# A change to a kernel

A Trainium2 kernel in Tile. Each change is traced through the code before it is run; then its result is given, and at the end why.

## The inputs

From the reference program:

~~~python
D_MODEL = 2048
BATCH = 1
SEQ = 512
DEPTH = 2
SSM_WIDTH = D_MODEL // 2
SSM_GROUP = 16
SSM_GROUPS = SSM_WIDTH // SSM_GROUP
SSM_STATE = 64
ATTN_WIDTH = D_MODEL - SSM_WIDTH
HEAD_DIM = 64
ATTN_HEADS = ATTN_WIDTH // (2 * HEAD_DIM)
MIX_WIDTH = SSM_WIDTH + ATTN_WIDTH
IN_WIDTH = 2 * SSM_WIDTH + 4 * ATTN_WIDTH
ROPE_THETA = 10000.0
Q_BLOCK = 128
NORM_EPS = 1e-6
DT_MIN = 1e-3
DT_MAX = 1e-1
kernel_name = "hybrid_s5_diffattn_adaln_trunk"
~~~

The reference program's inputs, by name, type and shape:

~~~text
x: float32 [1, 512, 2048]
c: float32 [1, 2048]
positions: int32 [1, 512]
norm_g: float32 [2, 2048]
w_ada: float32 [2, 2048, 6144]
b_ada: float32 [2, 6144]
w_in: float32 [2, 2048, 6144]
w_out: float32 [2, 2048, 2048]
ssm_a_re: float32 [2, 64, 64]
ssm_a_im: float32 [2, 64, 64]
ssm_b_re: float32 [2, 64, 64, 16]
ssm_b_im: float32 [2, 64, 64, 16]
ssm_c_re: float32 [2, 64, 16, 64]
ssm_c_im: float32 [2, 64, 16, 64]
ssm_d: float32 [2, 64, 16]
ssm_log_step: float32 [2, 64]
w_glu: float32 [2, 1024, 2048]
b_glu: float32 [2, 2048]
lam_q1: float32 [2, 64]
lam_k1: float32 [2, 64]
lam_q2: float32 [2, 64]
lam_k2: float32 [2, 64]
sub_g: float32 [2, 128]
final_g: float32 [2048]
~~~

## The kernel

This version passes the check below. Parts that the changes do not touch are left out, as marked.

~~~python
import math
from contextlib import ExitStack
import numpy as np
import concourse.bass as bass
import concourse.tile as tile
from concourse import mybir
from concourse._compat import with_exitstack
F32 = mybir.dt.float32
F32R = mybir.dt.float32r
BF16 = mybir.dt.bfloat16
I32 = mybir.dt.int32
AF = mybir.ActivationFunctionType
ALU = mybir.AluOpType
AX = mybir.AxisListType
DEPTH = 2
D = 2048
S = 512
P = 128
KT = D // P
NG = 64
EPS = 1e-6
NEG = -1.0e30
MAGIC = 12582912.0
PP_NG = 0
PP_BA = PP_NG + DEPTH * 16
PP_BG = PP_BA + DEPTH * 32
PP_SG = PP_BG + DEPTH * 16
PP_C = PP_SG + DEPTH
PP_ARE = PP_C + 16
PP_AIM = PP_ARE + DEPTH * NG
PP_W = PP_AIM + DEPTH * NG
CS_ID = 0
CS_MASK = CS_ID + P
CS_INVF = CS_MASK + P
CS_SG1 = CS_INVF + 1
CS_SG2 = CS_SG1 + 1
CS_SGR = CS_SG2 + 1
CS_TAP = CS_SGR + 1
CS_W = CS_TAP + P
UL = 32 + 16 + 48 + 16 + 32
NR = 2
NH = 4
SHARED = 8192
SIDE = 2560
WARM = 80
def idle(n):
    for _ in range(3 * n):
        yield
class Prog:
    def __init__(self, ctx, tc, io):
# ... lines 51 to 53 left out
        sp = ctx.enter_context(tc.tile_pool(name="sb", bufs=1))
        pp = ctx.enter_context(tc.tile_pool(name="ps", bufs=1, space=bass.MemoryType.PSUM))
        dp = ctx.enter_context(tc.tile_pool(name="dr", bufs=1, space=bass.MemoryType.DRAM))
        self.sp = sp
        self.hth = sp.tile([P, KT, S], F32R, name="hth")
        self.htl = sp.tile([P, KT, S], F32R, name="htl")
        self.hi = [sp.tile([P, 1024], F32R, name=f"hi{i}") for i in range(NH)]
        self.lo = [sp.tile([P, 1024], F32R, name=f"lo{i}") for i in range(NH)]
        self.TOT = 52992 - 2 * KT * S - 2 * NH * 1024 - SHARED - SIDE
        self.sb = sp.tile([P, self.TOT], F32, name="sb")
        self.top = 0
        self.bank = [pp.tile([P, 512], F32, name=f"bk{i}") for i in range(8)]
        self.sc = self.bank[5:7]
        self.uD = [dp.tile([1024, 512], F32, name=f"uD{i}") for i in range(DEPTH)]
        self.yD = [dp.tile([NG, P, 64], F32, name=f"yD{i}") for i in range(DEPTH)]
        self.kD = [dp.tile([112 + NG * 2048], F32, name=f"kD{i}") for i in range(DEPTH)]
        self.vD = [dp.tile([S, 1024], F32, name=f"vD{i}") for i in range(DEPTH)]
        self.yaD = [dp.tile([8, P, 512], F32, name=f"yaD{i}") for i in range(DEPTH)]
        self.xD = dp.tile([S, D], F32, name="xD")
        self.zD = [dp.tile([8, P, 512], F32, name=f"zD{i}") for i in range(DEPTH)]
        self.csD = dp.tile([2, 32, 512], F32, name="csD")
# ... lines 75 to 77 left out
        self.steps = 0
        self.raw = [self.alloc(1024) for _ in range(NR)]
        self.raw_at, self.raw_used = {}, {}
        self.n_dma = self.n_split = self.n_done = 0
        self.n_units = DEPTH * UL
    def alloc(self, n):
        a = self.top
        self.top += n
        assert self.top <= self.TOT, (self.top, self.TOT)
        return a
    def v(self, off, n):
        return self.sb[:, off:off + n]
    def shared(self, n, dt, name):
        return self.sp.tile([P, n], dt, name=name, tag="shared")
    def side(self, dt, name):
        self.sd = self.sp.tile([P, SIDE], dt, name=name, tag="side")
    def v2(self, off, n):
        return self.sd[:, off:off + n]
    def act(self, out, in_, func, **kw):
        self.nc.scalar.activation(out=out, in_=in_, func=func, **kw)
    def tt(self, out, a, b, op):
        self.nc.vector.tensor_tensor(out=out, in0=a, in1=b, op=op)
    def ts(self, out, a, s1, op0, s2=None, op1=None):
        if op1 is None:
            self.nc.vector.tensor_scalar(out=out, in0=a, scalar1=s1, scalar2=None, op0=op0)
        else:
            self.nc.vector.tensor_scalar(out=out, in0=a, scalar1=s1, scalar2=s2, op0=op0, op1=op1)
    def stt(self, out, a, s, b, op0, op1):
        self.nc.vector.scalar_tensor_tensor(out=out, in0=a, scalar=s, in1=b, op0=op0, op1=op1)
    def dma(self, out, in_):
        self.nc.gpsimd.dma_start(out=out, in_=in_)
    def mm(self, out, l, r, a, z):
        return self.nc.tensor.matmul(out, lhsT=l, rhs=r, start=a, stop=z)
    def mm3(self, ps, lh, ll, rh, rl, first, last):
        self.mm(ps, lh, rh, first, False)
        self.mm(ps, lh, rl, False, False)
        self.mm(ps, ll, rh, False, last)
    def tr(self, out, in_):
        return self.nc.tensor.transpose(out, in_, self.ident)
    def exp_acc(self, out, x, t, w):
        k, r, p = t
        M = ALU.mult
        A = ALU.add
# ... lines 121 to 137 left out
    def sincos(self, co, si, x, t):
        n, z, s, c, q = t
        M = ALU.mult
        A = ALU.add
# ... lines 142 to 171 left out
    def rsqrt(self, y, x, t):
        for _ in self.rsqrt_ops(y, x, t):
            pass
    def rsqrt_ops(self, y, x, t):
        M = ALU.mult
# ... lines 177 to 190 left out
    def cmul(self, orr, oi, ar, ai, br, bi, t):
        M = ALU.mult
        self.tt(orr, ar, br, M)
        self.tt(t, ai, bi, M)
        self.tt(orr, orr, t, ALU.subtract)
        yield from idle(1)
        self.tt(oi, ar, bi, M)
        self.tt(t, ai, br, M)
        self.tt(oi, oi, t, ALU.add)
    def step(self, pe=None, evac=None, units=1, first=False):
        self.steps += 1
        if first:
            self._evacs()
        due = [f for n, f in self.deferred if n <= self.steps]
# ... lines 205 to 217 left out
    def _evacs(self):
        evacs, self.evacs = self.evacs, []
        for f in evacs:
            f()
    def spawn(self, prio, g, early=False):
        if not early:
            next(g)
        self.bg.append((prio, g))
        self.bg.sort(key=lambda e: e[0])
    def busy(self, g):
        return any(e[1] is g for e in self.bg)
    def _phase(self):
        for e in list(self.bg):
            try:
                next(e[1])
            except StopIteration:
                self.bg.remove(e)
    def later(self, n, f):
        self.deferred.append((self.steps + n, f))
    def drain(self, g):
        while self.busy(g):
            self.step(units=0)
    def raw_of(self, u):
        return self.raw_at.get(u, self.raw[u % NR])
    def stream_ahead(self, most=99):
        nc = self.nc
        while True:
            moved = False
            u = self.n_dma
            if u < self.n_units and self.raw_used.get(self.raw_of(u), -1) < self.n_split:
                self.raw_used[self.raw_of(u)] = u
                nc.sync.dma_start(out=self.v(self.raw_of(u), 1024), in_=self.io["w"][u])
                self.n_dma += 1
                moved = True
            if most and self.n_split < self.n_dma and self.n_split < self.n_done + NH:
                most -= 1
                u = self.n_split
                raw = self.v(self.raw_of(u), 1024)
                h = self.hi[u % NH]
                self.act(h, raw, AF.Copy)
                self.tt(self.lo[u % NH], raw, h.bitcast(F32), ALU.subtract)
                self.n_split += 1
                moved = True
            if not moved:
                return
    def unit(self, u):
        assert self.n_done <= u < self.n_split, (self.n_done, u, self.n_split)
        return self.hi[u % NH], self.lo[u % NH]
class Names:
    pass
def build(ctx, tc, io):
    q = Prog(ctx, tc, io)
    nc = q.nc
    M, A, SUB = ALU.mult, ALU.add, ALU.subtract
    v = q.v
    bank = q.bank
    hth, htl = q.hth, q.htl
    cst = q.alloc(CS_W)
    par = q.alloc(PP_W)
    q.ident = v(cst + CS_ID, P)
    idm = v(q.alloc(128), 128).bitcast(BF16)
    idb, maskb = idm[:, 0:P], idm[:, P:]
    ones = v(q.alloc(P), P)
    cos_o, sin_o = q.alloc(512), q.alloc(512)
    COS, SIN = v(cos_o, 512), v(sin_o, 512)
    cs_o = q.alloc(16)
    mod_o = [(q.alloc(16), q.alloc(16)) for _ in range(DEPTH)]
    lam_o = q.alloc(DEPTH)
    sgl_o = q.alloc(DEPTH)
    bgh_o = q.alloc(DEPTH * 8)
    small_o = q.alloc(64)
    aRaw = [q.alloc(1024) for _ in range(2)]
    aAcc = q.alloc(512)
    R5 = q.alloc(4416)
    RA = q.top
    RAN = q.TOT - q.top
    v2 = q.v2
    def pc(col, n=1):
        return v(par + col, n)
    def cc(col, n=1):
        return v(cst + col, n)
    def layout(base, limit, **sizes):
        r = Names()
        o = base
        for name, (count, n) in sizes.items():
            got = []
            for _ in range(count):
                got.append(o)
                o += n
            setattr(r, name, got if count > 1 else got[0])
        assert o <= base + limit, (o - base, limit)
        return r
    ra = layout(RA, RAN, x=(2, 512), za=(2, 512), v=(1, 512), p0=(1, 768), p1=(1, 1024),
                wt0=(1, 384), wt1=(1, 512), of=(1, 512), sw=(1, 512), sm=(2, 32))
    ra.p, ra.wt = [ra.p0, ra.p1], [ra.wt0, ra.wt1]
    qa_o, kb_o, kl_o = [0, 512], [1024, 1536], 2048
    s5 = layout(R5, 4416, U=(2, 512), BE=(2, 384), K=(2, 128), D=(2, 128), PR=(1, 512),
                PI=(1, 512), GR=(1, 512), GI=(1, 512), A8=(1, 64))
    s5.g1, s5.g2 = s5.GR, s5.GI
    s5.run = (((v2, 0, 0, 7), (v2, 2048, 7, 1)), ((v, ra.of, 0, 7), (v2, 2192, 7, 1)))
    s5.A, s5.T = ra.p[0], ra.wt[0] - 128
    s5.tab = [RA + 2048 + 64 * i for i in range(24)]
    s5.tw = RA + 3584
    sh = layout(0, SHARED, X=(1, NG * 65), A=(1, 1024), B=(2, 1024))
    gl = layout(R5, 4416, gate=(1, D), g=(2, 512), zs=(2, 512))
    yst_o = [RA + 2048 + 512 * i for i in range(8)]
    no = layout(RA, RAN, xn=(3, D), ssq=(4, 8), t=(4, 4))
    no.hf, no.ot = [0, 512], [1024, 1536]
    ut_o = no.ot
    fg_o = no.xn[2]
    vst_o = [no.xn[0] + 512 * i for i in range(4)]
    ada_o = [RA, RA + 1024]
    nc.sync.dma_start(out=v(cst, CS_W), in_=io["cst"])
    nc.sync.dma_start(out=v(par, PP_W), in_=io["par"])
    xt = [q.shared(4 * D, F32, "x0")]
    q.side(F32, "sd0")
    def xv(st, c0=0, n=D):
        return xt[0][:, st * D + c0:st * D + c0 + n]
    x_in = io["x"]
    for st in range(4):
        nc.sync.dma_start(out=xv(st), in_=x_in[st * P:(st + 1) * P, :])
    nc.vector.memset(ones, 1.0)
    nc.vector.tensor_copy(out=idb, in_=cc(CS_ID, P))
    nc.vector.tensor_copy(out=maskb, in_=cc(CS_MASK, P))
    t16 = v(small_o, 16)
    q.act(t16, pc(PP_C, 16), AF.Tanh, scale=0.5)
    q.stt(v(cs_o, 16), t16, 1.0, pc(PP_C, 16), A, M)
    q.ts(v(cs_o, 16), v(cs_o, 16), 0.5, M)
    def setup_gen():
        yield from idle(6)
        tw = [v(RA + 128 * i, 128) for i in range(10)]
        posi = v(RA + 1280, 128).bitcast(I32)
        for b in range(4):
            q.dma(posi[b * 32:(b + 1) * 32, :], io["positions"][0, b * 128:(b + 1) * 128].partition_broadcast(32))
        lv = v(RA + 1408, DEPTH * 256)
        q.dma(lv, io["lam"].partition_broadcast(P))
        yield from idle(2)
        nc.vector.tensor_copy(out=tw[0], in_=posi)
        q.ts(tw[0], tw[0], cc(CS_INVF), M)
        yield from idle(1)
        yield from q.sincos(tw[6], tw[7], tw[0], tw[1:6])
        yield from idle(1)
        for b in range(4):
            for i, w in enumerate((tw[6], tw[7])):
                q.dma(q.csD[i, :, b * 128:(b + 1) * 128], w[b * 32:(b + 1) * 32, :])
        yield from idle(2)
        for b in range(4):
            for i, w in enumerate((COS, SIN)):
                q.dma(w[b * 32:(b + 1) * 32, :], q.csD[i])
        lv4 = lv.rearrange("p (l f d) -> p l f d", l=DEPTH, f=4)
        lp = v(RA + 128, DEPTH * 128)
        lp4 = lp.rearrange("p (l f d) -> p l f d", l=DEPTH, f=2)
        q.tt(lp4, lv4[:, :, 0:2, :], lv4[:, :, 2:4, :], M)
        ls = v(small_o + 16, 2 * DEPTH)
        nc.vector.tensor_reduce(out=ls, in_=lp.rearrange("p (a d) -> p a d", d=64), axis=AX.X, op=A)
        le = v(small_o + 20, 2 * DEPTH)
        yield from q.exp_acc(le, ls, [v(small_o + 24 + 4 * i, 4) for i in range(3)], 4)
        for l in range(DEPTH):
            li = 0.8 - 0.6 * math.exp(-0.3 * l)
            q.tt(v(lam_o + l, 1), v(small_o + 20 + 2 * l, 1), v(small_o + 21 + 2 * l, 1), SUB)
            q.ts(v(lam_o + l, 1), v(lam_o + l, 1), li, A, -1.0, M)
            q.ts(v(sgl_o + l, 1), pc(PP_SG + l), 0.5 * (1.0 - li), M)
            q.ts(v(bgh_o + 8 * l, 8), pc(PP_BG + 16 * l + 8, 8), 0.5, M)
        zz = v(RA + 1024, 112)
        nc.vector.memset(zz[0:1, :], 0.0)
        for l in range(DEPTH):
            q.dma(q.kD[l][0:112].unsqueeze(0), zz[0:1, :])
        yield from idle(2)
        q.ts(SIN, SIN, cc(CS_SGR), M)
    def ada_acc(raw, h, acc=None, first=False):
        for k in range(2):
            kk = 2 * h + k
            t = raw[:, 512 * k:512 * k + 512]
            a = v(aAcc, 512) if acc is None else acc[k]
            if kk == 0 or first:
                q.ts(a, t, v(cs_o + kk, 1), M)
            else:
                q.stt(a, t, v(cs_o + kk, 1), a, M, A)
    def ada_sum(c):
        b = bank[4]
        if c < 8:
            for k in range(4):
                q.mm(b[:, k:k + 1], v(aAcc + P * k, P), ones[:, 0:1], True, True)
        else:
            q.mm(b, ones, v(aAcc, 512), True, True)
    def ada_out(l, c):
        b = bank[4]
        if c < 8:
            k0 = 4 * (c % 4)
            f_o, s_o = mod_o[l]
            bb = pc(PP_BA + 32 * l + 16 * (c // 4) + k0, 4)
            if c < 4:
                q.tt(v(s_o + k0, 4), b[:, 0:4], bb, A)
            else:
                q.tt(v(f_o + k0, 4), b[:, 0:4], bb, A)
                q.stt(v(f_o + k0, 4), v(f_o + k0, 4), 1.0, pc(PP_NG + 16 * l + k0, 4), A, M)
        else:
            g0 = gl.gate + (c - 8) * 512
            q.tt(v(g0, 512), b, v(g0, 512), A)
    def ada_gen(l, chunks, ring, per, gate=False, late=0):
        units = [(c, h) for c in chunks for h in range(8)]
        def load(i):
            if i < len(units):
                c, h = units[i]
                nc.sync.dma_start(out=v(ring[i % len(ring)], 1024), in_=io["wada"][l, c, h])
        if gate:
            q.dma(v(gl.gate, D), io["bgate"][l].partition_broadcast(P))
        for i in range(len(ring)):
            load(i)
        yield
        yield
        yield
        def acc(i, n):
            for k in range(i, i + n):
                ada_acc(v(ring[k % len(ring)], 1024), units[k][1])
                load(k + len(ring))
        i = 0
        while i < len(units):
            c, h = units[i]
            n = per if isinstance(per, int) else per[i // 8]
# ... lines 438 to 447 left out
            if h + n == 8:
                if i == len(units):
                    yield from idle(late)
                yield
# ... lines 452 to 458 left out
    def norm_ops(st, ncol):
        y, xx, t = (v(no.t[i] + st, 1) for i in range(3))
        nc.vector.tensor_reduce(out=xx, in_=v(no.ssq[st], ncol), axis=AX.X, op=A)
        yield
        q.ts(xx, xx, 1.0 / D, M, EPS, A)
        yield
        yield from q.rsqrt_ops(y, xx, t)
    def norm_stats(st, ncol):
        for _ in norm_ops(st, ncol):
            pass
        return v(no.t[0] + st, 1)
    woven = [iter(())]
    def hb_norm(st):
        q.act(v(no.xn[st % 3], D), xv(st), AF.Copy, scale=v(no.t[0] + st, 1))
    TB = (7, 0, 1, 4)
    def hb_trans(xn, tb):
        for kb in range(4):
            for k in range(4):
                q.tr(bank[tb[kb]][:, k * P:(k + 1) * P], xn[:, (4 * kb + k) * P:(4 * kb + k + 1) * P])
    def hb_scale(l, kbs=range(4)):
        f_o, s_o = mod_o[l]
        for kb in kbs:
            for k in range(4):
                kk = 4 * kb + k
                t, x = v2(512 * kb + k * P, P), bank[TB[kb]][:, k * P:(k + 1) * P]
                if kb % 2 == 0:
                    q.act(t, x, AF.Identity, scale=v(f_o + kk, 1), bias=v(s_o + kk, 1))
                else:
                    q.ts(t, x, v(f_o + kk, 1), M, v(s_o + kk, 1), A)
                    next(woven[0], 0)
    def hb_split(st, kbs=(0, 2, 1, 3)):
        for kb in kbs:
            dh = hth[:, 4 * kb:4 * kb + 4, st * P:(st + 1) * P]
            dl = htl[:, 4 * kb:4 * kb + 4, st * P:(st + 1) * P]
            hf3 = v2(512 * kb, 512).rearrange("p (k s) -> p k s", k=4)
            q.act(dh, hf3, AF.Copy)
            q.tt(dl, hf3, dh.bitcast(F32), SUB)
            next(woven[0], 0)
    S5 = [Names() for _ in range(DEPTH)]
    for o in S5:
        o.d = o.u = o.r = o.v = 0
        o.done = o.read = False
    def s5_load_be(l, j, lo):
        q.dma(v(s5.BE[j % 2], 384), io["be"][l, j, :, lo:lo + 384])
    def s5_load_u(l, j):
        src = q.uD[l][j * P:(j + 1) * P, :].rearrange("(g q) (s c) -> (q s) g c", q=16, c=64)
        q.dma(v(s5.U[j % 2], 512).rearrange("p (g c) -> p g c", c=64), src)
    def tab3(o):
        return v(o, 512).rearrange("p (g t) -> p g t", t=8)
    def s5_prep(l):
        T = [v(x, 64) for x in s5.tab]
        are, aim = pc(PP_ARE + NG * l, NG), pc(PP_AIM + NG * l, NG)
        lst, step, xr, th, er, co, si = T[0:7]
        q.dma(lst, io["lstep"][l].partition_broadcast(P))
# ... lines 513 to 521 left out
        PR, PI, GR, GI, TW = (tab3(x) for x in (s5.PR, s5.PI, s5.GR, s5.GI, s5.tw))
# ... lines 523 to 528 left out
        q.tt(den, den, t0, A)
        nc.vector.reciprocal(out=den, in_=den)
        yield from idle(1)
        q.tt(fr, nr, are, M)
# ... lines 533 to 539 left out
        yield from idle(1)
        nc.vector.tensor_copy(out=PR[:, :, 0], in_=a1r)
        nc.vector.tensor_copy(out=PI[:, :, 0], in_=a1i)
        for n in (1, 2, 4):
            ar = PR[:, :, n - 1].unsqueeze(2).to_broadcast([P, NG, n])
            ai = PI[:, :, n - 1].unsqueeze(2).to_broadcast([P, NG, n])
            yield from q.cmul(PR[:, :, n:2 * n], PI[:, :, n:2 * n], ar, ai, PR[:, :, 0:n], PI[:, :, 0:n], TW[:, :, 0:n])
            yield from idle(1)
        nc.vector.tensor_copy(out=GR[:, :, 0], in_=fr)
        nc.vector.tensor_copy(out=GI[:, :, 0], in_=fi)
        frb = fr.unsqueeze(2).to_broadcast([P, NG, 7])
        fib = fi.unsqueeze(2).to_broadcast([P, NG, 7])
# ... lines 552 to 555 left out
    def s5_gen(l):
        o = S5[l]
        GR, GI = tab3(s5.GR), tab3(s5.GI)
        s5_load_be(l, 0, 0)
        q.dma(v(s5.D[0], 128), io["ssm_d"][l, 0:P].partition_broadcast(P))
        yield from idle(1)
        nc.vector.memset(o.X[:, :, 0], 0.0)
        yield from idle(1)
        IC = [[None] * 8 for _ in range(2)]
        for i in range(2):
            for f, a, g0, n in s5.run[i]:
                t = f(a, 144 * n).rearrange("p (g e) -> p g e", e=144)
                q.act(t[:, :, 0:P], q.ident.unsqueeze(1).to_broadcast([P, n, P]), AF.Copy)
                for g in range(n):
                    IC[i][g0 + g] = t[:, g]
        yield from idle(1)
        def place(g):
            return (q.sc + [bank[4]])[g // 3], (P if g >= 6 else 0) + (g % 3) * 144
        def wide(b):
            n = 3 if b < 2 else 2
            o0 = P if b == 2 else 0
            return (q.sc + [bank[4]])[b][:, o0:o0 + 144 * n].rearrange("p (g e) -> p g e", e=144)
        def built(j):
            kk = v(s5.K[j % 2], 128)
# ... lines 580 to 588 left out
            for b in range(3):
                w3 = wide(b)
                g0, n = 3 * b, w3.shape[1]
                q.act(o.B[j % 2][:, P * g0:P * (g0 + n)].rearrange("p (g e) -> p g e", e=P), w3[:, :, 0:P], AF.Copy)
            o.r = j + 1
        for j in range(8):
# ... lines 595 to 599 left out
            R = o.A[j % 2]
# ... lines 601 to 619 left out
            for g in range(8):
                b, c0 = place(g)
                q.mm(b[:, c0:c0 + 144], R[:, g * P:(g + 1) * P], IC[j % 2][g], True, True)
            yield
        while o.v < 6:
# ... lines 625 to 629 left out
    def s5_state_gen(l):
        o = S5[l]
        todo = got = 0
        while o.v < 8:
            yield
            if todo > o.v:
                j = o.v
                q.act(o.X[:, 8 * j:8 * j + 8, 1:65], bank[3].rearrange("p (g c) -> p g c", c=64), AF.Copy)
                o.v = j + 1
            if got < 8 and o.d > got and o.v >= got - 1:
                s5_load_u(l, got)
                got += 1
                def there(n=got):
                    o.u = n
# ... lines 644 to 646 left out
            if j < 8 and o.u > j and o.r > j:
                U = v(s5.U[j % 2], 512)
                for g in range(8):
                    q.mm(bank[3][:, g * 64:(g + 1) * 64], o.B[j % 2][:, g * P:(g + 1) * P],
                         U[:, g * 64:(g + 1) * 64], True, True)
                todo = j + 1
            yield
        X = o.X
        PR, PI = tab3(s5.PR), tab3(s5.PI)
# ... lines 656 to 668 left out
        def load_m(j):
            base = q.kD[l][16384 * j:16384 * (j + 1)]
            src = bass.AP(base.tensor, base.offset, [[16, P], [2048, 8], [1, P]])
            q.dma(o.B[j % 2].rearrange("p (g f) -> p g f", g=8), src)
# ... lines 673 to 676 left out
        def gelu(j):
            b = bank[3 - j % 2]
            g1, g2 = v(s5.g1, 512), v(s5.g2, 512)
            q.act(g1, b, AF.Square)
            q.act(g1, g1, AF.Copy, scale=0.044715, bias=1.0)
            q.tt(g1, g1, b, M)
            q.act(g1, g1, AF.Tanh, scale=math.sqrt(2.0 / math.pi))
            q.stt(g2, g1, 1.0, b, A, M)
            dst = q.yD[l][8 * j:8 * j + 8].rearrange("g r c -> r g c")
            q.dma(dst, g2.rearrange("p (g c) -> p g c", c=64))
        for j in range(8):
# ... lines 688 to 692 left out
            O = o.A[j % 2]
# ... lines 694 to 707 left out
            U = v(s5.U[j % 2], 512)
            for g in range(8):
                q.mm(b[:, g * 64:(g + 1) * 64], Mb[:, g], U[:, g * 64:(g + 1) * 64], True, False)
                q.mm(b[:, g * 64:(g + 1) * 64], O[:, g * P:(g + 1) * P], X[:, 8 * j + g, 0:64], False, True)
            yield
        o.read = True
        yield
        gelu(7)
        o.done = True
        yield
        yield
    def attn_gen(l, h):
        n = h % 2
        V, Z = v(ra.v, 512), v(ra.za[n], 512)
        KL = v2(kl_o, 512)
        OF = v(ra.of, 512)
# ... lines 724 to 728 left out
        def pt(i):
            return v(ra.p[i % 2], 1024 if i % 2 else 768).rearrange("p (m k) -> p m k", m=2)
        def scores(i):
            N = (i + 1) * P
            assert S5[l].r == 8
            for m in range(2):
                qa, r = v2(qa_o[m] + i * P, P), slice(64 * m, 64 * m + 64)
                q.mm(q.sc[m][:, 0:N], qa, v2(kb_o[m], N), True, False)
                q.mm(q.sc[m][:, 0:N], qa[r], KL[r, 0:N], False, False)
                q.mm(q.sc[m][:, i * P:N], idb, maskb, False, True)
        def softmax(i):
            N = (i + 1) * P
            assert S5[l].read
            for m in range(2):
                nc.vector.tensor_reduce(out=nmx[:, m:m + 1], in_=q.sc[m][:, 0:N], axis=AX.X, op=ALU.max)
            q.ts(nmx, nmx, -0.125, M)
            for m in range(2):
                q.act(pt(i)[:, m, 0:N], q.sc[m][:, 0:N], AF.Exp, scale=0.125, bias=nmx[:, m:m + 1],
                      accum_out=ssum[:, 2 * i + m:2 * i + m + 1])
        def mix(i):
            N = (i + 1) * P
            nc.vector.reciprocal(out=ngc, in_=s1[:, i, 1:2])
            q.stt(ngc, s1[:, i, 0:1], v(lam_o + l, 1), ngc, M, M)
            q.stt(pt(i)[:, 0, 0:N], pt(i)[:, 1, 0:N], ngc, pt(i)[:, 0, 0:N], M, A)
        def turn(i):
            for j in range(i + 1):
                q.tr(bank[7][:, j * P:(j + 1) * P], pt(i)[:, 0, j * P:(j + 1) * P])
        def turned(i):
            assert S5[l].done
            N = (i + 1) * P
            q.act(v(ra.wt[i % 2], N), bank[7][:, 0:N], AF.Copy)
        def values(i):
            assert S5[l].done
            b = bank[2][:, i * P:(i + 1) * P]
            for j in range(i + 1):
                q.mm(b, v(ra.wt[i % 2] + j * P, P), V[:, j * P:(j + 1) * P], j == 0, j == i)
        def valued(i):
            oi = OF[:, i * P:(i + 1) * P]
            q.act(oi, bank[2][:, i * P:(i + 1) * P], AF.Copy)
            q.act(v(ra.wt[i % 2], P), oi, AF.Square, accum_out=ssq[:, i:i + 1])
        for t in range(10):
            if t == 1:
                q.dma(V.rearrange("p (j e) -> p j e", j=4),
                      q.vD[l][:, h * P:(h + 1) * P].rearrange("(j p) e -> p j e", p=P))
            if 0 <= t - 2 < 4:
                mix(t - 2)
            if t == 8:
                nc.vector.reciprocal(out=t_a, in_=s1[:, :, 0])
                q.tt(t_b, t_a, t_a, M)
                q.tt(t_b, t_b, ssq, M)
                q.ts(t_b, t_b, 1.0 / P, M, EPS, A)
                q.rsqrt(t_c, t_b, ssq)
                q.tt(t_c, t_c, t_a, M)
                for i in range(4):
                    q.act(OF[:, i * P:(i + 1) * P], OF[:, i * P:(i + 1) * P], AF.Copy, scale=t_c[:, i:i + 1])
            yield
            for lag, f in ((3, turned), (4, valued), (1, softmax)):
                if 0 <= t - lag < 4:
                    f(t - lag)
            if t == 9:
                q.stt(Z, bank[2], v(sgl_o + l, 1), Z, M, M)
                q.dma(q.yaD[l][h], Z)
            yield
            for lag, f in ((0, scores), (3, values), (2, turn)):
                if 0 <= t - lag < 4:
                    f(t - lag)
            if t == 8:
                for i in range(4):
                    q.tr(bank[2][:, i * P:(i + 1) * P], OF[:, i * P:(i + 1) * P])
            yield
    ring = [v(a, 1024) for a in aRaw + [R5, R5 + 1024, RA, RA + 1024, RA + 4096, RA + 5120]] + [v2(no.ot[0], 1024)]
    order = [(c, h) for c in range(8) for h in range(8)]
    acc2 = ((v(aAcc, 512), v2(2048, 512)), (COS, SIN))
    PEH = {c: (3, 6) if c % 2 else (3,) for c in range(8)}
    PEH[0] = tuple(range(8))
    FB = (2, 3, 5, 6)
    FU = (7, 0)
    def first_load(i):
        if i < len(order):
            c, h = order[i]
            nc.sync.dma_start(out=ring[i % len(ring)], in_=io["wada"][0, c, h])
    row_o = no.hf[0]
    def first_out(c):
        f_o, s_o = mod_o[0]
        for o, b0, c0 in ((f_o, 16, 0), (s_o, 0, 2)):
            d = v(o + 2 * c, 2)
            q.tt(d, bank[4][:, 4 * c + c0:4 * c + c0 + 2], pc(PP_BA + b0 + 2 * c, 2), A)
        d = v(f_o + 2 * c, 2)
        q.stt(d, d, 1.0, pc(PP_NG + 2 * c, 2), A, M)
    def first_mod(k):
        f_o, s_o = mod_o[0]
        x = xT[:, :, k, :]
        t = v2(no.hf[k % 2], 512)
        hi, lo = hth[:, k], htl[:, k]
        f, sft = v(f_o + k, 1), v(s_o + k, 1)
        q.act(t.rearrange("p (s c) -> p s c", s=4), x, AF.Identity, scale=f, bias=sft)
        q.act(hi, t, AF.Copy)
        q.tt(lo, t, hi.bitcast(F32), SUB)
    def first_rows(c):
        wh, wl = q.unit(3 * (c // 2) + 2 * (c % 2))
        for st in range(4):
            for k in range(2):
                kk = 2 * c + k
                q.mm3(bank[FB[st]], hth[:, kk, st * P:(st + 1) * P], htl[:, kk, st * P:(st + 1) * P],
                      wh[:, k * 512:(k + 1) * 512], wl[:, k * 512:(k + 1) * 512], kk == 0, kk == KT - 1)
        q.n_done += 1 - c % 2
    def first_ucols(c, a):
        wh, wl = q.unit(3 * (c // 2) + 1)
        for k in range(2):
            kk = 2 * c + k
            c0 = (kk % 4) * 256 + a * P
            q.mm3(bank[FU[a]], wh[:, c0:c0 + P], wl[:, c0:c0 + P], hth[:, kk], htl[:, kk], kk == 0, kk == KT - 1)
        if a == 1:
            q.n_done += 2 * (c % 2)
    def first_part(i):
        c, h = order[i]
        r = ring[i % len(ring)]
        if h in PEH[c]:
            for a in range(2):
                q.mm(bank[1][0:1, :], v(cs_o + 2 * h + a, 1), r[:, 512 * a:512 * a + 512], h == PEH[c][0] and a == 0, len(PEH[c]) == 8 and h == 7 and a == 1)
        else:
            ada_acc(r, h, acc2[c % 2], h == min(set(range(8)) - set(PEH[c])))
        first_load(i + len(ring))
    def first_sum(c):
        for a in range(2 if len(PEH[c]) < 8 else 0):
            q.mm(bank[1][0:1, :], ones[:, 0:1], acc2[c % 2][a], False, a == 1)
    def first_turn(c):
        row = v2(row_o, 512)[0:1, :]
        q.act(row, bank[1][0:1, :], AF.Copy)
        for k in range(4):
            q.mm(bank[4][:, 4 * c + k:4 * c + k + 1], row[:, P * k:P * k + P], ones[0:1, 0:1], True, True)
    for i in range(len(ring)):
        first_load(i)
    q.stream_ahead(0)
    prep = s5_prep(0)
    def more_prep(n):
        for _ in range(3 * n):
            next(prep, 0)
    for i in range(WARM):
        q.mm(bank[1][:, 0:256], idb, idm, True, True)
    more_prep(10)
    for st in range(4):
        q.act(hth[:, 4 * st:4 * st + 4].rearrange("p k s -> p (k s)"), xv(st), AF.Square, accum_out=v(no.ssq[st], 1))
    y4, x4, t4 = (v(no.t[i], 4) for i in range(3))
    q.ts(x4, v(no.ssq[0], 32).rearrange("p (s c) -> p s c", c=8)[:, :, 0], 1.0 / D, M, EPS, A)
    q.rsqrt(y4, x4, t4)
    xT = xt[0].rearrange("p (s k c) -> p s k c", s=4, k=KT)
    def x_norm(st):
        q.act(xv(st), xv(st), AF.Copy, scale=y4[:, st:st + 1])
    todo = []
    at = [0]
    def parts(n):
        for _ in range(n):
            i = at[0]
            if i == len(order):
                return
            c, h = order[i]
            at[0] += 1
            if i % 16 in (9, 10) or i > 16 and i % 16 == 1:
                q.stream_ahead(1)
            if todo and h == 4:
                todo.pop(0)()
            first_part(i)
            if h == 7:
                first_sum(c)
    parts(4)
    x_norm(0)
    for st in range(4):
        tb = ((0, 2, 3, 5), (6, 7, 0, 2))[st % 2]
        if st < 3:
            x_norm(st + 1)
        hb_trans(xv(st), tb)
        for kb in range(4):
            q.act(xv(st, 512 * kb, 512), bank[tb[kb]], AF.Copy)
        parts(1)
    more_prep(99)
    for c in range(8):
        parts(8 * c + 8 - at[0])
        if todo:
            todo.pop(0)()
        parts(2)
        if c == 7:
            q.stream_ahead(1)
        first_turn(c)
        if todo:
            todo.pop(0)()
        first_out(c)
        for k in (2 * c, 2 * c + 1):
            first_mod(k)
        todo += [lambda c=c: first_rows(c), lambda c=c: first_ucols(c, 0), lambda c=c: first_ucols(c, 1)]
    while todo:
        todo.pop(0)()
    rot = [0]
    def next_bank():
        rot[0] += 1
        return bank[rot[0] % 2]
    vn = [0]
    def layer(l):
        u0 = l * UL
        last = l == DEPTH - 1
        o = S5[l]
        def rows3(b, st, wh, wl, kks, w, first, fin):
            for k, kk in enumerate(kks):
                q.mm3(b, hth[:, kk, st * P:(st + 1) * P], htl[:, kk, st * P:(st + 1) * P],
                      wh[:, k * w:(k + 1) * w], wl[:, k * w:(k + 1) * w],
                      first and k == 0, fin and k == len(kks) - 1)
        def v_out(b, st, cb):
            t = v2(ut_o[vn[0] % 2], 256)
            vn[0] += 1
            q.act(t, b, AF.Copy)
            q.dma(q.vD[l][st * P:(st + 1) * P, cb * 256:(cb + 1) * 256], t)
        VB = (2, 7, 0, 1, 5, 6) if l == 0 else (0, 1, 2, 7, 5, 6)
        def v_bank(st, cb):
            i = 4 * (cb - (2 if l == 0 else 1)) + st
            assert i < 4 or o.r == 8
            return bank[VB[i % 6]][:, 0:256]
        def v_step(un, cb, kc):
            def pe():
                wh, wl = q.unit(un)
                for st in (2, 3, 1, 0) if l > 0 and cb == 1 and kc == 0 else range(4):
                    rows3(v_bank(st, cb), st, wh, wl, range(4 * kc, 4 * kc + 4), 256, kc == 0, kc == 3)
            def evac():
                for st in range(4):
                    v_out(v_bank(st, cb), st, cb)
            q.step(pe, evac if kc == 3 else None)
        def u_out(j, b):
            ut = v2(ut_o[j % 2], 512)
            q.act(ut.rearrange("p (s c) -> p s c", s=8),
                  b.rearrange("p (c s) -> p s c", s=8)[:, ::-1, :], AF.Copy)
            q.dma(q.uD[l][j * P:(j + 1) * P, :], ut)
            def there():
                o.d = j + 1
            q.later(2, there)
        def start_s5():
            t = q.shared(SHARED, F32, f"ss{l}")
            o.X = t[:, sh.X:sh.X + NG * 65].rearrange("p (g c) -> p g c", c=65)
            o.A = [t[:, sh.A:sh.A + 1024], v(s5.A, 1024)]
            o.T = v(s5.T, 1024)
            o.B = [t[:, b:b + 1024] for b in sh.B]
            o.gen = s5_gen(l)
            o.sgen = s5_state_gen(l)
            q.spawn(1, o.gen, True)
            q.spawn(2, o.sgen, True)
        start_s5()
        phase = Names()
        phase.out = False
        def ada_chain():
            if not last:
                yield from ada_gen(l + 1, (4, 5), aRaw, 1)
            while not o.done:
                yield from idle(1)
            yield from ada_gen(l, (8, 9, 10, 11), aRaw, 1, True)
            if not last:
                yield from ada_gen(l + 1, (0, 1), aRaw, 1)
                while not phase.out:
                    yield from idle(1)
                yield from ada_gen(l + 1, (2, 3, 6, 7), aRaw + ada_o, 2)
        if l == 0:
            q.spawn(5, setup_gen(), True)
        rest = ada_chain()
        q.spawn(3, rest, True)
        def col_units(un, b, lh, ll, kn=KT, evac=None):
            nu = kn // 8
            for hf in range(nu):
                def pe():
                    wh, wl = q.unit(un + hf)
                    for k in range(8):
                        kk = 8 * hf + k
                        q.mm3(b, wh[:, k * P:(k + 1) * P], wl[:, k * P:(k + 1) * P], lh[:, kk], ll[:, kk],
                              kk == 0, kk == kn - 1)
                q.step(pe, evac if hf == nu - 1 else None)
            return un + nu
        if l == 0:
            def first_out():
                for st in range(4):
                    t = v(vst_o[st], 512)
                    q.act(t, bank[FB[st]], AF.Copy)
                    q.dma(q.vD[0][st * P:(st + 1) * P, 0:512], t)
            q.evacs += [lambda: u_out(0, bank[FU[0]]), lambda: u_out(1, bank[FU[1]]), first_out]
# ... lines 1008 to 1019 left out
            def z_out(j=j, b=b):
                zs = v(ra.za[j % 2], 512)
                q.act(zs, b, AF.Tanh, scale=0.5)
                q.stt(zs, zs, 1.0, b, A, M)
                q.dma(q.zD[l][j], zs)
            un = col_units(un, b, hth, htl, evac=z_out)
        def rope(kind):
            x, sw = v(ra.x[kind], 512), v(ra.sw, 512)
            q.tt(x, x, COS, M)
            q.tt(sw, sw, SIN, M)
            q.tt(x, x, sw, A)
        def qk_split(kind):
            x = v(ra.x[kind], 512)
            for m in range(2):
                r, far = slice(64 * m, 64 * m + 64), slice(64 - 64 * m, 128 - 64 * m)
                if kind == 0:
                    kb = v2(kb_o[m], 512)
                    q.act(kb[r], x[r], AF.Copy)
                    q.act(kb[far], x[r], AF.Copy)
                    q.tt(v2(kl_o, 512)[r], x[r], kb[r].bitcast(F32), SUB)
                else:
                    qa = v2(qa_o[m], 512)
                    q.act(qa[r], x[r], AF.Copy)
                    q.tt(qa[far], x[r], qa[r].bitcast(F32), SUB)
        def glu_gen(hgth, hgtl):
            y4 = q.yD[l].rearrange("g (s e) c -> g s e c", e=16)
            stage = gl.g + gl.zs
            def load(j):
                for e in range(2):
                    nc.sync.dma_start(
                        out=v(stage[j % 4], 512)[64 * e:64 * e + 64, :].rearrange("p (s c) -> p s c", c=64),
                        in_=y4[:, :, 2 * j + e, :])
# ... lines 1052 to 1054 left out
            for j in range(8):
                g = v(stage[j % 4], 512)
                q.act(hgth[:, j], g, AF.Copy, scale=0.5)
                q.stt(hgtl[:, j], g, 0.5, hgth[:, j].bitcast(F32), M, SUB)
                if j < 4:
# ... lines 1060 to 1062 left out
        for h in range(8):
            if h == 6:
                assert o.done and not q.busy(o.gen) and not q.busy(o.sgen)
                gt = q.shared(8192, F32R, f"gt{l}").rearrange("p (a k s) -> p a k s", a=2, k=8)
                hgth, hgtl = gt[:, 0], gt[:, 1]
                gg = glu_gen(hgth, hgtl)
                q.spawn(4, gg, True)
            for kind in range(3):
                b = next_bank()
                def qk_out(b=b, kind=kind):
                    x, sw = v(ra.x[kind], 512), v(ra.sw, 512)
                    q.act(x, b, AF.Copy)
                    for a in range(4):
                        nc.sync.dma_start(out=sw[a * 32:(a + 1) * 32, :], in_=x[(a ^ 1) * 32:((a ^ 1) + 1) * 32, :])
                    q.later(2 - kind, lambda: rope(kind))
                    q.later(3 - kind, lambda: qk_split(kind))
                def za_out(b=b, h=h):
                    z = v(ra.za[h % 2], 512)
                    q.act(z, b, AF.Tanh, scale=0.5)
                    q.stt(z, z, 1.0, b, A, M)
                    q.spawn(0, attn_gen(l, h))
# ... lines 1084 to 1086 left out
        def next_of_3():
            turns[0] += 1
            return bank[(0, 1, 3)[turns[0] % 3]]
        def z_load(j):
            q.dma(v(gl.zs[j % 2], 512), q.zD[l][j])
        def ys_split(j):
            t = v(gl.g[j % 2], 512)
            q.act(hth[:, j], t, AF.Copy, scale=0.25)
            q.stt(htl[:, j], t, 0.25, hth[:, j].bitcast(F32), M, SUB)
        def ya_load():
            for k in range(8):
                nc.sync.dma_start(out=v(yst_o[k], 512), in_=q.yaD[l][k])
        def ya_split(k):
            t = v(yst_o[k], 512)
            q.act(hth[:, 8 + k], t, AF.Copy)
            q.tt(htl[:, 8 + k], t, hth[:, 8 + k].bitcast(F32), SUB)
        z_load(0)
        z_load(1)
        for j in range(8):
# ... lines 1106 to 1111 left out
            def a_out(j=j, ysr=ysr, zs=zs, ba=ba):
                q.stt(ysr, ba.rearrange("p (s c) -> p c s", s=8), pc(PP_BG + 16 * l + j),
                      zs.rearrange("p (c s) -> p c s", s=8), A, M)
            def b_out(j=j, ysr=ysr, th=zs, bb=bb):
                q.act(th, bb, AF.Tanh, scale=0.5, bias=v(bgh_o + 8 * l + j, 1))
                q.stt(ysr, th.rearrange("p (s c) -> p c s", s=8), 1.0, ysr, A, M)
                ys_split(j)
                if j < 6:
                    z_load(j + 2)
# ... lines 1121 to 1124 left out
            if j >= 6:
                q.evacs.append(lambda j=j: [ya_split(k) for k in range(4 * (j - 6) + 2, 4 * (j - 6) + 4)])
        phase.out = True
        q.side(F32, f"sd{l + 1}")
        if not last:
            def later_prep():
                yield from idle(2)
                yield from s5_prep(l + 1)
            prep = later_prep()
            q.spawn(4, prep, True)
        xt[0] = q.shared(4 * D, F32, f"x{l + 1}")
        xs = x_in if l == 0 else q.xD
        for st in range(4):
            nc.gpsimd.dma_start(out=xv(st), in_=xs[st * P:(st + 1) * P, :])
        def out_evac(b, st, cb, c0, w):
            t = v2(no.ot[st % 2] if cb < 4 else 2048 + 256 * (st % 2), w)
            x = xv(st, c0, w)
            q.tt(t, b, v(gl.gate + c0, w), M)
            q.tt(x, x, t, A)
            q.act(t, x, AF.Square, accum_out=v(no.ssq[st] + cb, 1))
        for cb in range(4):
            w = 512 if cb < 3 else 256
            c0 = 512 * cb
            bs = [bank[i][:, 0:w] for i in ((0, 1, 2, 3), (5, 6, 7, 0), (1, 2, 3, 5), (6, 7, 0, 1))[cb]]
            nu = 8 if cb < 3 else 4
            kp = 16 // nu
            for hh in range(nu):
                def pe():
                    wh, wl = q.unit(un)
                    for st in range(4):
                        rows3(bs[st], st, wh, wl, range(hh * kp, (hh + 1) * kp), w, hh == 0, hh == nu - 1)
                def evac(bs=bs, cb=cb, c0=c0, w=w):
                    for st in range(4):
                        out_evac(bs[st], st, cb, c0, w)
                q.step(pe, evac if hh == nu - 1 else None, first=cb > 0 and hh == 0)
                un += 1
        assert not q.busy(rest) and (last or not q.busy(prep))
        if not last:
            q.raw_at = {un + 6: aRaw[0], un + 7: aRaw[1]}
        c0 = 1792
        LB = (2, 3, 5, 6)
        if last:
            q.dma(v(fg_o, D), io["final_g"].partition_broadcast(P))
        def last_cols(st, hh):
            wh, wl = q.unit(un + hh)
            rows3(bank[LB[st]][:, 0:256], st, wh, wl, range(4 * hh, 4 * hh + 4), 256, hh == 0, hh == 3)
        def row_out(st):
            out_evac(bank[LB[st]][:, 0:256], st, 4, c0, 256)
            if not last:
                nc.gpsimd.dma_start(out=q.xD[st * P:(st + 1) * P, :], in_=xv(st))
        def row_norm(st):
            norm_stats(st, 5)
            hb_norm(st)
        def row_fin(st):
            row_out(st)
            y = norm_stats(st, 5)
            xn = v(no.xn[st % 2], D)
            q.stt(xn, xv(st), y, v(fg_o, D), M, M)
            nc.sync.dma_start(out=io["out"][st * P:(st + 1) * P, :], in_=xn)
        def cols(st):
            q.step(lambda: [last_cols(st, hh) for hh in range(4)], units=0)
        def turn_rows(st):
            q.step(lambda: hb_trans(v(no.xn[st % 3], D), TB), units=0)
        if last:
            for st in range(3):
# ... lines 1190 to 1212 left out
        if last:
            q.step(units=0)
            return
        u1 = u0 + UL
        def v_rows(st, hh):
            wh, wl = q.unit(u1 + hh)
            rows3(bank[LB[st]][:, 0:256], st, wh, wl, range(4 * hh, 4 * hh + 4), 256, hh == 0, hh == 3)
        def v_rows_out(st):
            t = v2(2048 + 256 * (st % 2), 256)
            q.act(t, bank[LB[st]][:, 0:256], AF.Copy)
            q.dma(q.vD[l + 1][st * P:(st + 1) * P, 0:256], t)
        q.evacs += [lambda: [None for _ in woven[0]], lambda: hb_norm(2), lambda: row_out(3),
# ... lines 1225 to 1238 left out
def trunk(ctx: ExitStack, tc: tile.TileContext, io):
    with tc.manual_schedule():
        build(ctx, tc, io)
def _layout(x, c, positions, norm_g, w_ada, b_ada, w_in, w_out, ssm_a_re, ssm_a_im, ssm_b_re, ssm_b_im,
# ... lines 1243 to 1248 left out
    def put_cols(u, m):
        for h in range(m.shape[0] // 1024):
            w[u + h] = m[h * 1024:(h + 1) * 1024].reshape(8, P, P).transpose(1, 0, 2).reshape(P, 1024)
        return u + m.shape[0] // 1024
    for l in range(DEPTH):
        u = l * UL
# ... lines 1255 to 1257 left out
        def put_v(u, cb):
            m = wv[:, :, 256 * cb:256 * (cb + 1)].reshape(4, 4, P, 256)
            w[u:u + 4] = m.transpose(0, 2, 1, 3).reshape(4, P, 1024)
            return u + 4
        if l == 0:
            wu = wi[:, 0:256].reshape(KT, P, 256)
# ... lines 1264 to 1305 left out
    def pk(a):
        return a.reshape(-1, P).T
    par = np.empty((P, PP_W), f)
    par[:, PP_NG:PP_BA] = pk(norm_g)
    par[:, PP_BA:PP_BG] = pk(np.ascontiguousarray(b_ada[:, 0:2 * D]))
    par[:, PP_BG:PP_SG] = pk(b_glu)
    par[:, PP_SG:PP_C] = pk(sub_g)
# ... lines 1313 to 1326 left out
    cst[:, CS_SGR] = np.where(r % 64 < 32, -1.0, 1.0)
    return dict(
        x=np.ascontiguousarray(x[0]), positions=np.ascontiguousarray(positions), w=w,
        wada=wada.reshape(DEPTH, 12, 8, P, 1024), be=be.reshape(DEPTH, 8, P, 512), par=par, cst=cst,
# ... lines 1331 to 1334 left out
def kernel(**inputs):
# ... lines 1336 to 1341 left out
    for name, a in arrays.items():
        a = np.ascontiguousarray(a)
        feed[f"in_{name}"] = a
        io[name] = nc.dram_tensor(f"in_{name}", a.shape, mybir.dt.from_np(a.dtype), kind="ExternalInput").ap()
    io["out"] = nc.dram_tensor("out_0", (S, D), F32, kind="ExternalOutput").ap()
# ... lines 1347 to 1351 left out
~~~

## The check

Each version is built for the chip and then run in the instruction-level simulator with its race detector on. The run must end, and the outputs must be finite and agree with the reference within bounds. A version can fail by a data race, a semaphore race, a deadlock, NaN or inf, wrong values, a read of memory that it has not written, or a refusal by the build. The simulator fills memory that was never written with NaN and refuses most reads of bytes that still belong to an earlier tile. Tile gives a tile its slot at its first write; tiles of one tag take their slots in the order in which the code first writes them, while other ready work may be reordered; a deadlock over slots is found when the kernel is built. The race detector takes semaphore waits and drains, with what follows from them, as order. Queue order serves between TensorE's matmuls and transposes, except in the row-tile case below; on another engine it does not order a compute instruction's write after an earlier compute instruction's read, whatever the distance. It also counts as data races, when nothing orders them, two engines on one PSUM bank and 32-partition quadrant, reads included; two matmuls from different row tiles of one tiling mode into one bank and quadrant; and two Pool instructions in which different Q7 cores both read or both write the same 16 partitions, the cores being counted from each operand's start partition. A wait on an engine's compute instruction covers its earlier compute instructions. Most reads of SBUF or PSUM bytes last written under another tensor's name are refused, padding included.

## Change 1, to the kernel above

~~~diff
--- before.py
+++ after.py
@@ -337,6 +337,8 @@
     for st in range(4):
         nc.sync.dma_start(out=xv(st), in_=x_in[st * P:(st + 1) * P, :])
     nc.vector.memset(ones, 1.0)
+    zero = v(q.alloc(2), 2).bitcast(BF16)
+    nc.vector.memset(zero, 0.0)
     nc.vector.tensor_copy(out=idb, in_=cc(CS_ID, P))
     nc.vector.tensor_copy(out=maskb, in_=cc(CS_MASK, P))
     t16 = v(small_o, 16)
@@ -807,12 +809,18 @@
         if i < len(order):
             c, h = order[i]
             nc.sync.dma_start(out=ring[i % len(ring)], in_=io["wada"][0, c, h])
-    row_o = no.hf[0]
+    def first_bank(c):
+        return bank[(1, 4)[c % 2]]
+    def first_cols(c, t, rhs, first, fin):
+        if first:
+            q.mm(first_bank(c)[:, 0:4], idb, zero, True, False)
+        for k in range(4):
+            q.mm(first_bank(c)[:, k:k + 1], t[:, P * k:P * k + P], rhs, False, fin and k == 3)
     def first_out(c):
         f_o, s_o = mod_o[0]
         for o, b0, c0 in ((f_o, 16, 0), (s_o, 0, 2)):
             d = v(o + 2 * c, 2)
-            q.tt(d, bank[4][:, 4 * c + c0:4 * c + c0 + 2], pc(PP_BA + b0 + 2 * c, 2), A)
+            q.tt(d, first_bank(c)[:, c0:c0 + 2], pc(PP_BA + b0 + 2 * c, 2), A)
         d = v(f_o + 2 * c, 2)
         q.stt(d, d, 1.0, pc(PP_NG + 2 * c, 2), A, M)
     def first_mod(k):
@@ -845,18 +853,14 @@
         r = ring[i % len(ring)]
         if h in PEH[c]:
             for a in range(2):
-                q.mm(bank[1][0:1, :], v(cs_o + 2 * h + a, 1), r[:, 512 * a:512 * a + 512], h == PEH[c][0] and a == 0, len(PEH[c]) == 8 and h == 7 and a == 1)
+                first_cols(c, r[:, 512 * a:512 * a + 512], v(cs_o + 2 * h + a, 1),
+                           h == PEH[c][0] and a == 0, len(PEH[c]) == 8 and h == 7 and a == 1)
         else:
             ada_acc(r, h, acc2[c % 2], h == min(set(range(8)) - set(PEH[c])))
         first_load(i + len(ring))
     def first_sum(c):
         for a in range(2 if len(PEH[c]) < 8 else 0):
-            q.mm(bank[1][0:1, :], ones[:, 0:1], acc2[c % 2][a], False, a == 1)
-    def first_turn(c):
-        row = v2(row_o, 512)[0:1, :]
-        q.act(row, bank[1][0:1, :], AF.Copy)
-        for k in range(4):
-            q.mm(bank[4][:, 4 * c + k:4 * c + k + 1], row[:, P * k:P * k + P], ones[0:1, 0:1], True, True)
+            first_cols(c, acc2[c % 2][a], ones[:, 0:1], False, a == 1)
     for i in range(len(ring)):
         first_load(i)
     q.stream_ahead(0)
@@ -909,7 +913,6 @@
         parts(2)
         if c == 7:
             q.stream_ahead(1)
-        first_turn(c)
         if todo:
             todo.pop(0)()
         first_out(c)
~~~

### Trace

1. Hunks in order.
 - Setup: a two-word `q.alloc(2)`, viewed as BF16 `[P, 4]` and named `zero`, plus one VectorE memset.
 - `first_bank(c)`: PSUM bank 1 for even c, bank 4 for odd c. `first_cols` issues an opening bf16 matmul over columns 0:4, then four one-column fp32 matmuls. `row_o` goes.
 - `first_out`: reads columns `c0:c0+2` of that bank, not `4*c+c0` of bank 4.
 - `first_part`: the chunk `r` becomes the stationary operand and `cs_o` the moving one.
 - `first_sum`: the accumulators become stationary and `ones[:, 0:1]` moving. `first_turn` goes, with its ScalarE copy and its four turning matmuls.
 - The `first_turn(c)` call goes.

2. Shapes of the new matmuls. `t[:, P*k:P*k+P]` is `[128, 128]` fp32 and the moving operand is `[128, 1]` fp32, so the output is `[128, 1]`, matching `first_bank(c)[:, k:k+1]`. Column k gets the sum over p of `r[p, 128k+m] * cs[p]`, the transposed form of what the row and its turn gave. The opener is `idb` `[128, 128]` bf16 against `zero` `[128, 4]` bf16 into four fp32 columns. Every matmul contracts all 128 partitions, so no second row tile arises. Operands are in SBUF and outputs in PSUM, which is legal for TensorE.

3. Accumulation bits. Why is an opener used? Four columns accumulate side by side in one bank, and the Trainium skill (PSUM) says a first_mm clears the bits of the whole bank over the written quadrants. A start flag on each column would wipe its neighbours' bits. Here only the opener has `True`; it sets the bits of columns 0..3 and all later matmuls add. For c = 0, `PEH[0]` is 0..7: the opener is at h = 0, a = 0, and the end flag at h = 7, a = 1, k = 3. For c = 1, `PEH` is (3, 6): the opener is at h = 3 and `first_sum` closes with a = 1. For c = 2, `PEH` is (3,): the same. The scheme therefore gives the right sum provided the opener writes zero in all four columns.

4. Banks over time. The initial `parts(4)` and four `parts(1)` finish c = 0 in bank 1. In the main loop at c = 0, `parts(0)` does nothing and `parts(2)` issues i = 8, 9, which are h = 0, 1 of c = 1 and go to `ada_acc`. `first_out(0)` then reads bank 1 on VectorE. Chunk 1 opens bank 4 at i = 11. A middle trip, c = 3: `parts` reaches i = 31, then i = 32, 33 are h = 0, 1 of c = 4, again accumulated on VectorE, so no opener overtakes a pending read. At c = 7 no units remain. The reuse of bank 1 at c = 2 writes a tile that `first_out(0)` read earlier in code order, so the tile dependency carries it. The warm-up writes to bank 1 are TensorE writes ahead of other TensorE writes.

5. Who owns the bytes of `zero`? Setup order matters: `R5 = q.alloc(4416)`, then `RA = q.top`, then `RAN = q.TOT - q.top`. No `alloc` appears in the printed lines between that and the new line, since the `layout` calls only compute offsets from their bases. So `q.alloc(2)` returns `q.top`, which is exactly `RA`. `alloc` asserts only `top <= TOT`, which holds. `zero` is thus words RA and RA+1 of every partition, inside the scratch area that `ra`, `no` and the rings lay out from `RA`.

6. Is that area written between the memset and the openers? `ring = [v(a, 1024) for a in aRaw + [R5, R5 + 1024, RA, RA + 1024, RA + 4096, RA + 5120]] + [v2(no.ot[0], 1024)]` has nine slots, and slot 4 is `v(RA, 1024)`. The loop `for i in range(len(ring)): first_load(i)` comes before any `parts`, and `first_load(4)` DMAs `io["wada"][0, 0, 4]` over words RA..RA+1023. Nothing rewrites `zero` afterwards; its memset occurs once in the setup.

7. Is the outcome a race or an ordered overwrite? `zero` and the ring slot are views of one tile, `self.sb`, so the dependency tracking sees overlapping bytes: memset, then DMA, then the opener's read, then the next slot-4 load. No unordered access follows. The overwritten bytes were written under the same tile, so no stale-tile refusal arises either. The opener simply reads weights.

8. What the openers read, by hand. At c = 0, h = 0 (i = 0), slot 4 holds unit 4. After `first_part(4)` the slot is reloaded with unit 13, so c = 1's opener at i = 11 reads unit 13. c = 2's opener at i = 19 follows `first_part(13)`, which loaded unit 22. Chunk 7's opener at i = 59 reads unit 67's place, but `first_load` stops at 64, so the last load into slot 4, unit 58, is still there. No opener sees zeros.

9. What those bytes mean as bf16. Each partition holds two fp32 weights, read as four bf16 values: low half, high half, low half, high half. Columns 1 and 3 get ordinary truncated weights. Columns 0 and 2 get low mantissa bits taken as a bf16 number, whose exponent field is then close to arbitrary: magnitudes up to about 1e38, and all-ones exponents, which are NaN or infinity, about once in 256. With 128 partitions and two such columns there are 256 draws per opener and eight openers.

10. What the identity product does with them. Column n of the opener is the sum over p of `idb[p, m] * zero[p, n]`. One NaN or infinity at any p meets 0 in the other outputs and makes the whole column NaN. Even a finite column carries huge values into the modulation.

11. Does it reach the output? `first_out` puts columns 0 and 1 into `f_o` and columns 2 and 3 into `s_o`. `first_mod` uses both as scale and bias, writes `hth[:, k]`, and forms `lo` by `t - hi`, where an infinity also turns into NaN. `first_rows` and `first_ucols` then sum over all 16 k into every layer-0 value and state input, so the damage spreads everywhere.

12. Could the weights hide it? Only if the low halves of those fp32 words were zero; then the added high halves would give finite wrong sums instead. The kernel splits weights into `hi` and `lo` parts elsewhere, which suggests full fp32 data. The drawing code for `wada` is not printed.

13. The remaining removal: `row_o` and the ScalarE copy of bank 1 go away together with their only consumer, `first_turn`. `first_out` now waits on the last `first_cols` matmul through the bank tile. That closes.

14. Forecast: the overwrite of `zero` by the slot-4 load is certain on every schedule, ahead of any possible ordering question. Non-finite values in the modulation are the expected first sign, with finite but wrong values as the lesser alternative.

Verdict before the run: it produces NaN or inf (chance of passing: 3 in 100).

### Result

The version produced NaN or inf.

~~~text
NonfiniteError: sb_75 has 2 nan elements, 0.390625%
~~~

## Trying a fix

Steps 5 to 10 found this fault. In the message, 2 NaN at 0.390625% make 512 elements, which is `zero` read as `[128, 4]` bf16 out of `sb`. The two words need an owner below `RA`, taken before `RA = q.top`.

~~~diff
--- before.py
+++ after.py
@@ -289,4 +289,5 @@
     aRaw = [q.alloc(1024) for _ in range(2)]
     aAcc = q.alloc(512)
+    zero = v(q.alloc(2), 2).bitcast(BF16)
     R5 = q.alloc(4416)
     RA = q.top
@@ -338,5 +339,4 @@
         nc.sync.dma_start(out=xv(st), in_=x_in[st * P:(st + 1) * P, :])
     nc.vector.memset(ones, 1.0)
-    zero = v(q.alloc(2), 2).bitcast(BF16)
     nc.vector.memset(zero, 0.0)
     nc.vector.tensor_copy(out=idb, in_=cc(CS_ID, P))
~~~

With its words ahead of `R5`, `zero` lies under no ring slot or layout, so every opener adds zeros. `R5` and `RA` move up by two words. The printed allocations leave `RAN` at 6404 words against 6336 for `ra` and 6192 for `no`, so the asserts should hold unless left-out lines allocate more. The remaining risk is a fault in the column accumulation over banks 1 and 4 that the NaN hid; the printed order shows none. Chance of passing: 90 in 100.

The patched version passed the check.

The run confirms the cause: with `zero` ahead of `R5`, the sums over banks 1 and 4 also pass; the patched version was not run on a chip. The patch cures the fault and gives up two words of `RAN`. "every opener adds zeros" is loose: openers start with `True` and overwrite. An owner "below `RA`" is not the sole cure: words past the 6336 of `ra` would likely serve.

## Why change 1 failed

The code decides this case. `alloc` is a bump counter, and a base taken from it with `q.top` reserves nothing: whatever `layout` or a plain offset places from `RA` stays unknown to `alloc`. Before the change these lines were safe because the printed allocations all came ahead of `RA = q.top`. A chip would be harmed too: the DMA overwrites the same bytes there, and the opener would seed each sum with garbage (not run).

The trace in hindsight. The forecast before the first run was right, and by the right cause: steps 5 and 6 decided it.

Step 14 is false in "Non-finite values in the modulation are the expected first sign". The count of 2 in 512 has the size of the `zero` operand itself; a NaN sum would fill a whole column of 128, and `first_out` reads two columns at a time, 256 elements. The check caught the operand, so the spread in steps 10 and 11 was not run.

Step 10 is slightly too strong for a lone infinity, whose own row stays infinite while the rest of the column turns NaN. Step 11 is false in "every layer-0 value and state input", as said of its two functions: `first_rows` fills only columns 0:512 of the 1024 in `vD[0]`, and `first_ucols` only the first 256 of the 1024 rows in `uD[0]`.

Step 12 is too strong in "Only if the low halves of those fp32 words were zero": non-zero low halves whose exponent fields are never all ones are also finite as operands. Its doubt, resting on unprinted data, is settled: the low halves are not all zero. The condition that ends step 3, an opener that writes zero, is met in the patched version, and its sums agree with the reference.

To carry over. When a change adds an `alloc` to a bump allocator, check whether an earlier line has already taken the counter as the base of unreserved scratch, as `RA = q.top` does here, and which writes land on the new buffer's words before its last read. Check also that the new buffer's own writes hit no scratch that is still in use.
